# A change to a kernel

A Trainium2 kernel in Tile. Each change is traced through the code before it is run; then its result is given, and at the end why.

## The reference

~~~python
import math
import jax, jax.numpy as jnp
from jax import lax
import numpy as np
D_MODEL = 1024
BATCH = 1
SEQ = 512
DEPTH = 1
DEC_BATCH = 1
DEC_SEQ = 1024
PAST_LEN = 128
HEAD_DIM = 64
N_Q_HEADS = 8
N_KV_HEADS = 2
GROUP = N_Q_HEADS // N_KV_HEADS
ATTN_W = N_Q_HEADS * HEAD_DIM
KV_W = N_KV_HEADS * HEAD_DIM
POOL_WINDOWS = (2, 4, 8, 16)
POOL_CH = 128
POOL_W = POOL_CH * len(POOL_WINDOWS)
MIX_W = ATTN_W + POOL_W
IN_W = ATTN_W + 2 * KV_W + POOL_W
D_FF = 4 * D_MODEL
PLE_DIM = 256
GRID_W = 64
ROPE_THETA = 10000.0
ROPE_PAIRS = HEAD_DIM // 4
Q_BLOCK = 128
EPS = 1e-6
kernel_name = "hybrid_gqa_pool_encoder"
def _rmsnorm(x, g):
    xf = x.astype(jnp.float32)
    y = xf * lax.rsqrt(jnp.mean(xf * xf, axis=-1, keepdims=True) + EPS)
    return (y * g.astype(jnp.float32)).astype(x.dtype)
def _grid_angles(T):
    rows = T // GRID_W
    row = jnp.repeat(jnp.arange(rows, dtype=jnp.float32), GRID_W)
    col = jnp.tile(jnp.arange(GRID_W, dtype=jnp.float32), rows)
    inv_freq = ROPE_THETA ** (-jnp.arange(ROPE_PAIRS, dtype=jnp.float32) / ROPE_PAIRS)
    return row[:, None] * inv_freq[None, :], col[:, None] * inv_freq[None, :]
def _rope_half(x, ang):
    x1, x2 = x[..., :ROPE_PAIRS], x[..., ROPE_PAIRS:]
    c = jnp.cos(ang)[None, :, None, :]
    s = jnp.sin(ang)[None, :, None, :]
    return jnp.concatenate([x1 * c - x2 * s, x2 * c + x1 * s], axis=-1)
def _axial_rope(x, ang_row, ang_col):
    xf = x.astype(jnp.float32)
    half = HEAD_DIM // 2
    y = jnp.concatenate([_rope_half(xf[..., :half], ang_row),
                         _rope_half(xf[..., half:], ang_col)], axis=-1)
    return y.astype(x.dtype)
def _attention(q, k, v, q_g, k_g):
    B, T = q.shape[0], q.shape[1]
    ang_row, ang_col = _grid_angles(T)
    q = _axial_rope(_rmsnorm(q, q_g), ang_row, ang_col)
    k = _axial_rope(_rmsnorm(k, k_g), ang_row, ang_col)
    scale = 1.0 / math.sqrt(HEAD_DIM)
    nb = T // Q_BLOCK
    qb = q.reshape(B, nb, Q_BLOCK, N_KV_HEADS, GROUP, HEAD_DIM).transpose(1, 0, 2, 3, 4, 5)
    def block(qi):
        s = jnp.einsum('bqkgd,bskd->bkgqs', qi, k).astype(jnp.float32) * scale
        p = jax.nn.softmax(s, axis=-1).astype(v.dtype)
        return jnp.einsum('bkgqs,bskd->bqkgd', p, v)
    o = lax.map(block, qb)
    return o.transpose(1, 0, 2, 3, 4, 5).reshape(B, T, ATTN_W)
def _pool_mixer(u, w_pool, pool_scale):
    B, T, C = u.shape
    uf = u.astype(jnp.float32)
    cs = jnp.concatenate([jnp.zeros((B, 1, C), jnp.float32), jnp.cumsum(uf, axis=1)], axis=1)
    t = jnp.arange(T)
    outs = []
    for g, w in enumerate(POOL_WINDOWS):
        half = w // 2
        lo = jnp.clip(t - half, 0, T)
        hi = jnp.clip(t + half, 0, T)
        csg = cs[:, :, g * POOL_CH:(g + 1) * POOL_CH]
        win_sum = jnp.take(csg, hi, axis=1) - jnp.take(csg, lo, axis=1)
        mean = win_sum / (hi - lo).astype(jnp.float32)[None, :, None]
        outs.append(mean - uf[:, :, g * POOL_CH:(g + 1) * POOL_CH])
    d = jnp.stack(outs, axis=2).astype(u.dtype)
    y = jnp.einsum('btgc,gcd->btgd', d, w_pool).reshape(B, T, C)
    return y * pool_scale
def _layer(h, p_i, norm_mix_g, w_in, q_norm_g, k_norm_g, w_pool, pool_scale, w_out,
           norm_mlp_g, w_up, w_down, norm_ple_g, w_ple_gate, w_ple_proj):
    B, T, _ = h.shape
    a = _rmsnorm(h, norm_mix_g)
    z = a @ w_in
    q = z[..., :ATTN_W].reshape(B, T, N_Q_HEADS, HEAD_DIM)
    k = z[..., ATTN_W:ATTN_W + KV_W].reshape(B, T, N_KV_HEADS, HEAD_DIM)
    v = z[..., ATTN_W + KV_W:ATTN_W + 2 * KV_W].reshape(B, T, N_KV_HEADS, HEAD_DIM)
    u = z[..., ATTN_W + 2 * KV_W:]
    o_attn = _attention(q, k, v, q_norm_g, k_norm_g)
    o_pool = _pool_mixer(u, w_pool, pool_scale)
    h = h + jnp.concatenate([o_attn, o_pool], axis=-1) @ w_out
    m = _rmsnorm(h, norm_mlp_g)
    h = h + jnp.square(jax.nn.relu(m @ w_up)) @ w_down
    gate = jax.nn.sigmoid((_rmsnorm(h, norm_ple_g) @ w_ple_gate).astype(jnp.float32)).astype(h.dtype)
    h = h + gate * (p_i @ w_ple_proj)
    return h
def _trunk(x, p, norm_mix_g, w_in, q_norm_g, k_norm_g, w_pool, pool_scale, w_out,
           norm_mlp_g, w_up, w_down, norm_ple_g, w_ple_gate, w_ple_proj, final_norm_g):
    h = x
    for i in range(DEPTH):
        h = _layer(h, p[i], norm_mix_g[i], w_in[i], q_norm_g[i], k_norm_g[i], w_pool[i],
                   pool_scale[i], w_out[i], norm_mlp_g[i], w_up[i], w_down[i],
                   norm_ple_g[i], w_ple_gate[i], w_ple_proj[i])
    return _rmsnorm(h, final_norm_g)
def setup_inputs(seed: int = 0) -> dict:
    key = jax.random.key(seed)
    ks = jax.random.split(key, 20)
    f32 = jnp.float32
    def nrm(k, shape, scale):
        return jax.random.normal(k, shape, f32) * scale
    def gain(k, shape):
        return 1.0 + 0.05 * jax.random.normal(k, shape, f32)
    return {
        "x_prompt": nrm(ks[0], (BATCH, SEQ, D_MODEL), 1.0),
        "x_sample": nrm(ks[1], (DEC_BATCH, DEC_SEQ, D_MODEL), 1.0),
        "p_prompt": nrm(ks[2], (DEPTH, BATCH, SEQ, PLE_DIM), 1.0),
        "p_sample": nrm(ks[3], (DEPTH, DEC_BATCH, DEC_SEQ, PLE_DIM), 1.0),
        "norm_mix_g": gain(ks[4], (DEPTH, D_MODEL)),
        "w_in": nrm(ks[5], (DEPTH, D_MODEL, IN_W), D_MODEL ** -0.5),
        "q_norm_g": gain(ks[6], (DEPTH, HEAD_DIM)),
        "k_norm_g": gain(ks[7], (DEPTH, HEAD_DIM)),
        "w_pool": nrm(ks[8], (DEPTH, len(POOL_WINDOWS), POOL_CH, POOL_CH), POOL_CH ** -0.5),
        "pool_scale": gain(ks[9], (DEPTH, POOL_W)),
        "w_out": nrm(ks[10], (DEPTH, MIX_W, D_MODEL), MIX_W ** -0.5),
        "norm_mlp_g": gain(ks[11], (DEPTH, D_MODEL)),
        "w_up": nrm(ks[12], (DEPTH, D_MODEL, D_FF), D_MODEL ** -0.5),
        "w_down": nrm(ks[13], (DEPTH, D_FF, D_MODEL), D_FF ** -0.5),
        "norm_ple_g": gain(ks[14], (DEPTH, D_MODEL)),
        "w_ple_gate": nrm(ks[15], (DEPTH, D_MODEL, D_MODEL), D_MODEL ** -0.5),
        "w_ple_proj": nrm(ks[16], (DEPTH, PLE_DIM, D_MODEL), PLE_DIM ** -0.5),
        "final_norm_g": gain(ks[17], (D_MODEL,)),
    }
def reference(x_prompt, x_sample, p_prompt, p_sample, norm_mix_g, w_in, q_norm_g, k_norm_g,
              w_pool, pool_scale, w_out, norm_mlp_g, w_up, w_down, norm_ple_g, w_ple_gate,
              w_ple_proj, final_norm_g):
    y_prompt = _trunk(x_prompt, p_prompt, norm_mix_g, w_in, q_norm_g, k_norm_g, w_pool, pool_scale,
                      w_out, norm_mlp_g, w_up, w_down, norm_ple_g, w_ple_gate, w_ple_proj, final_norm_g)
    y_sample = _trunk(x_sample, p_sample, norm_mix_g, w_in, q_norm_g, k_norm_g, w_pool, pool_scale,
                      w_out, norm_mlp_g, w_up, w_down, norm_ple_g, w_ple_gate, w_ple_proj, final_norm_g)
    return (y_prompt, y_sample)
_drawn_inputs = setup_inputs
def setup_inputs(seed=0):
    import zlib
    import numpy as np
    out = dict(_drawn_inputs(seed))
    spreads = {}
    factors = {'q_norm_g': 8.0, 'k_norm_g': 8.0, 'norm_ple_g': 24.969}
    for name, (base, spread) in spreads.items():
        noise = np.random.default_rng([zlib.crc32(name.encode()), seed]).standard_normal(out[name].shape)
        drawn = base * np.exp(spread * noise) if base else spread * noise
        out[name] = __import__('jax').numpy.asarray(drawn.astype(out[name].dtype))
    for name, factor in factors.items():
        out[name] = (out[name] * factor).astype(out[name].dtype)
    return out
~~~

## The kernel

This version passes the check below. Parts that the changes do not touch are left out, as marked.

~~~python
import math
from collections import deque
from contextlib import ExitStack
import concourse.bass as bass
import concourse.tile as tile
from concourse import mybir
from concourse._compat import with_exitstack
F32 = mybir.dt.float32
F32R = mybir.dt.float32r
AF = mybir.ActivationFunctionType
ALU = mybir.AluOpType
AX = mybir.AxisListType
PSUM = bass.MemoryType.PSUM
DRAM = bass.MemoryType.DRAM
NOSYNC = mybir.DependencyInfo(mybir.DependencyClass.NoSync, mybir.DependencyReason.DATA)
P = 128
D = 1024
KD = D // P
EPS = 1e-6
NQ, NKV, HD = 8, 2, 64
NH = NQ + NKV
WINDOWS = (2, 4, 8, 16)
PAD = 8
SEQS = ((0, 8), (8, 4))
NT = 12
NF = 32
CH = 512
SLOT = 2 * (CH + 2 * PAD)
NSLOT = 49
@with_exitstack
def encoder_layer(ctx, tc, xT, xn, xr, pT, w1, w2, w_pool, w_out, w_up, w_down, w_gate, w_proj,
# ... lines 32 to 34 left out
    ve, sc, gp, sy = nc.vector, nc.scalar, nc.gpsimd, nc.sync
    class pe:
        @staticmethod
        def matmul(*a, **k):
            last_pe[0] = nc.tensor.matmul(*a, **k).ins
# ... lines 40 to 42 left out
    def load(dst, src):
        ins = sy.dma_start(dst, src).ins
        if last_pe[0] is not None:
            tc.add_manual_dep(ins, last_pe[0].name, NOSYNC, reason="not before its turn")
    def as32(ap):
        return ap.bitcast(F32)
    def flat(ap):
        return as32(ap).rearrange("p a b -> p (a b)" if len(ap.shape) == 3 else "p a b c -> p (a b c)")
    const = ctx.enter_context(tc.tile_pool(name="const", bufs=1))
    small = ctx.enter_context(tc.tile_pool(name="small", bufs=4))
    slots = ctx.enter_context(tc.tile_pool(name="slots", bufs=NSLOT))
    dram = ctx.enter_context(tc.tile_pool(name="dram", bufs=1, space=DRAM))
    pst = ctx.enter_context(tc.tile_pool(name="pst", bufs=2, space=PSUM))
    eng = mybir.EngineType
    ctx.enter_context(tc.manual_schedule(engines={eng.PE, eng.Activation, eng.DVE, eng.Pool}))
    def slot(shape, dt, name):
        n = math.prod(shape[1:])
        full = slots.tile([P, SLOT], dt, tag="s", name=name)
        v = full[:, 0:n]
        if len(shape) == 3:
            v = v.rearrange("p (a b) -> p a b", a=shape[1])
        elif len(shape) == 4:
            v = v.rearrange("p (a b c) -> p a b c", a=shape[1], b=shape[2])
        return v
    def tp_ps(name):
        return pst.tile([P, CH], F32, tag="tp", name=name)
    def psum_tags(**tags):
        pool = tc.alloc_tile_pool(name="ps_" + "_".join(tags), bufs=1, space=PSUM, reuse_waits="tile")
        def get(tag, name):
            return pool.tile([P, tags[tag][0] * CH], F32, tag=tag, name=name, bufs=tags[tag][1])
        return get, pool.release
    mhalf = const.tile([P, NH], F32, name="mhalf")
    gp.memset(mhalf, -0.5)
    def rstd_of(ss, eps, name, n=1):
        r = small.tile([P, NH], F32, tag="rstd", name=name, bufs=6)
# ... lines 78 to 80 left out
    def three(a, b):
        return ((a[0], b[0]), (a[0], b[1]), (a[1], b[0]))
    qs_d = [dram.tile([P, NQ * P], F32, name=f"qs_d{t}") for t in range(NT)]
    yT_d = [[dram.tile([P, D], F32, name=f"yT_d{c}_{g}") for g in range(4)] for c in range(3)]
    ps, ps_free = psum_tags(z=(3, 2))
    xt, W1, W2 = {}, {}, {}
    def load_x(t, parts=(slice(0, KD),)):
        raw = slot([P, KD, P], F32, f"xt{t}")
        for part in parts:
            load(raw[:, part], xT[t][:, part])
        return raw
    def split_x(t, raw, part=slice(0, KD)):
        if part.start == 0:
            xt[t] = [slot([P, KD, P], F32R, f"x{t}_{i}") for i in range(2)]
        hi, lo = (x[:, part] for x in xt[t])
        sc.copy(hi, raw[:, part])
        ve.tensor_tensor(lo, raw[:, part], as32(hi), op=ALU.subtract)
    def load_xn(t):
        nat = slot([P, D], F32, f"xn{t}")
        load(nat, xn[t * P:(t + 1) * P, :])
        return nat
    def stat_x(t, nat):
        ss = small.tile([P, 1], F32, tag="ss", name=f"ssx{t}")
        sc.activation(nat, nat, AF.Square, scale=1.0 / math.sqrt(D), accum_out=ss)
        rx[t] = rstd_of(ss, EPS, f"rx{t}")
    rx = {}
    w2raw = {}
    gmix_sb = const.tile([P, KD], F32, name="gmix_sb")
    def load_w(k):
        raw = slot([P, D], F32, f"w1r{k}")
# ... lines 111 to 133 left out
    for k in range(1, KD):
# ... lines 135 to 137 left out
        if k == 1:
            split_x(1, x1)
    n0, n1 = load_xn(0), load_xn(1)
    x2, n2 = load_x(2), load_xn(2)
    stat_x(0, n0)
    stat_x(1, n1)
    id_sb = const.tile([P, P], F32, name="id_sb")
    load(id_sb, ident)
    gple_sb = const.tile([P, KD], F32, name="gple_sb")
    load(gple_sb, g_ple)
    gmlp_sb = const.tile([P, KD], F32, name="gmlp_sb")
    load(gmlp_sb, g_mlp)
    gfin_sb = const.tile([P, KD], F32, name="gfin_sb")
    load(gfin_sb, g_fin)
    mean_sb = const.tile([P, P], F32R, name="mean_sb")
    gp.memset(as32(mean_sb), 1.0 / D)
    gp.tensor_scalar(mean_sb, as32(mean_sb), 1.0, 1.0, op0=ALU.mult, op1=ALU.mult)
    psc_sb = const.tile([P, 4], F32, name="psc_sb")
    load(psc_sb, p_scale)
    edge_sb = const.tile([P, 4, 2 * PAD], F32, name="edge_sb")
# ... lines 158 to 161 left out
    for nm, g in (("q", q_g), ("k", k_g)):
        graw = small.tile([P, HD], F32, tag="graw", name=f"g{nm}", bufs=2)
        load(graw, g)
        if nm == "k":
            gp.tensor_scalar(graw, graw, 8.0, None, op0=ALU.mult)
        tb = slot([P, 2, 8, HD], F32, f"tab{nm}")
        for i in range(2):
# ... lines 169 to 172 left out
            tab[nm, i] = tb[:, i]
    def transpose4(dst, src):
        for i in range(4):
            pe.transpose(dst[:, i * P:(i + 1) * P], src[:, i * P:(i + 1) * P], id_sb)
    zs = {}
    def mm_k(t, k):
        if k == 0:
            zs[t] = ps("z", f"z{t}")
        z = zs[t]
        for i, (x_, w_) in enumerate(((0, 0), (0, 1), (1, 0))):
            st, sp = (k == 0 and i == 0), (k == KD - 1 and i == 2)
            x = xt[t][x_][:, k, :]
            pe.matmul(z[:, 0:512], x, W1[k][w_][:, 0:512], start=st, stop=sp)
            pe.matmul(z[:, 512:1024], x, W1[k][w_][:, 512:1024], start=st, stop=sp)
            pe.matmul(z[:, 1024:1280], x, W2[k][w_], start=st, stop=sp)
    ks, vs, uT = {}, {}, {}
    def start_chunk(c):
        ks[c] = [slot([P, NKV, CH], F32R, f"ks{c}_{i}") for i in range(2)]
        vs[c] = slot([P, 4, NKV, P], F32R, f"vs{c}")
# ... lines 192 to 200 left out
    def evac(t, s):
        j = t - SEQS[s][0]
        c, b = t // 4, t % 4
        z = zs.pop(t)
        xt.pop(t)
        r = rx.pop(t)[:, 0:1]
        s1 = slot([P, D], F32, f"ea{t}")
        s2 = slot([P, D], F32, f"eb{t}")
        qz = s1[:, 0:NH * HD].rearrange("p (h d) -> p h d", h=NH)
        kd = s1[:, NH * HD:NH * HD + 256].rearrange("p (g e d) -> p g e d", g=NKV, e=2)
        un, qd = s2[:, 0:512], s2[:, 512:1024].rearrange("p (h d) -> p h d", h=NQ)
        sc.activation(un, z[:, 768:1280], AF.Copy, scale=r)
        sc.activation(s1[:, 0:NH * HD], z[:, 0:NH * HD], AF.Copy, scale=r)
        vsrc = z[:, 640:768].rearrange("p (g d) -> p g d", g=NKV)
        sc.activation(vs[c][:, b, :, 0:HD], vsrc, AF.Copy, scale=r)
        ve.scalar_tensor_tensor(vs[c][:, b, :, HD:P], vsrc, r, as32(vs[c][:, b, :, 0:HD]),
                                op0=ALU.mult, op1=ALU.subtract)
        a = slot([P, NH, HD], F32, f"ra{t}")
        ve.tensor_tensor(a, qz, qz, op=ALU.mult)
        hs = small.tile([P, NH], F32, tag="hs", name=f"hs{t}", bufs=2)
        ve.tensor_reduce(hs, a, axis=AX.X, op=ALU.add)
        hr = rstd_of(hs, HD * EPS, f"hr{t}", NH)
        ev[t] = (un, s2[:, 512:1024], s1[:, NH * HD:NH * HD + 256], (j, qz, a, qd, kd, hr))
    def rotary(t):
        j, qz, a, qd, kd, hr = ev[t][3]
        ve.tensor_tensor(qz, qz, hr.unsqueeze(2).to_broadcast([P, NH, HD]), op=ALU.mult)
        for dst, i in ((a, 0), (qz, 1)):
            ve.tensor_tensor(dst[:, 0:NQ], qz[:, 0:NQ],
                             tab["q", i][:, j, :].unsqueeze(1).to_broadcast([P, NQ, HD]), op=ALU.mult)
            ve.tensor_tensor(dst[:, NQ:NH], qz[:, NQ:NH],
                             tab["k", i][:, j, :].unsqueeze(1).to_broadcast([P, NKV, HD]), op=ALU.mult)
        ve.tensor_tensor(qd[:, :, 0:32], a[:, 0:NQ, 0:32], qz[:, 0:NQ, 32:64], op=ALU.subtract)
        ve.tensor_tensor(qd[:, :, 32:64], a[:, 0:NQ, 32:64], qz[:, 0:NQ, 0:32], op=ALU.add)
        def dup(ap):
            return ap.unsqueeze(2).to_broadcast([P, NKV, 2, 32])
        ve.tensor_tensor(kd[:, :, :, 0:32], dup(a[:, NQ:NH, 0:32]), dup(qz[:, NQ:NH, 32:64]), op=ALU.subtract)
        ve.tensor_tensor(kd[:, :, :, 32:64], dup(a[:, NQ:NH, 32:64]), dup(qz[:, NQ:NH, 0:32]), op=ALU.add)
    def turn_u(t):
        c, b = t // 4, t % 4
        if c not in uT:
            start_u(c)
        up = tp_ps(f"up{t}")
        transpose4(up, ev[t][0])
        upv = up.rearrange("p (i g t) -> p i g t", i=2, g=2)
        if t == 3:
            start_u(1)
        for i in range(2):
            sc.copy(uT[c][i][:, :, PAD + b * P:PAD + (b + 1) * P], upv[:, i])
            if t == 3:
                sc.copy(uT[1][i][:, :, 0:PAD], upv[:, i, :, P - PAD:P])
            if t == 4:
                sc.copy(uT[0][i][:, :, PAD + CH:], upv[:, i, :, 0:PAD])
    def turn_qk(t):
        c, b = t // 4, t % 4
        _, qd, kd, _ = ev.pop(t)
        qp = tp_ps(f"qp{t}")
        transpose4(qp, qd)
        kp = tp_ps(f"kp{t}")
        for i in range(NKV):
            pe.transpose(kp[:, i * P:(i + 1) * P], kd[:, i * P:(i + 1) * P], id_sb)
        qs = slot([P, 4, 2, P], F32R, f"qs{t}")
        qpv = qp.rearrange("p (i t) -> p i t", i=4)
        for e in range(2):
            h0, l0 = (0, HD) if e == 0 else (HD, 0)
            sc.copy(qs[h0:h0 + HD, :, e, :], qpv[h0:h0 + HD])
            ve.tensor_tensor(qs[l0:l0 + HD, :, e, :], qpv[h0:h0 + HD], as32(qs[h0:h0 + HD, :, e, :]),
                             op=ALU.subtract)
        sy.dma_start(qs_d[t], as32(qs).rearrange("p i e t -> p (i e t)"))
        kpv = kp[:, 0:NKV * P].rearrange("p (g t) -> p g t", g=NKV)
        kh, kl = ks[c]
        sc.copy(kh[:, :, b * P:(b + 1) * P], kpv)
        ve.tensor_tensor(kl[:, :, b * P:(b + 1) * P], kpv, as32(kh[:, :, b * P:(b + 1) * P]), op=ALU.subtract)
# ... lines 273 to 277 left out
    gp.tensor_tensor(wp[1], wpr, as32(wp[0]), op=ALU.subtract)
    def pool_window(c, g):
        w, W_ = WINDOWS[g], CH + 2 * PAD
        src = uT[c][g // 2][:, g % 2]
        ab = slot([P, 2, W_], F32, f"win{c}{g}")
        cur, oth = ab[:, 0], ab[:, 1]
        lo, hi, h = 1, W_, 1
        gp.tensor_tensor(cur[:, lo:hi], src[:, lo - 1:hi - 1], src[:, lo:hi], op=ALU.add)
        yield
        while 2 * h < w:
            lo, hi = lo + h, hi - h
            gp.tensor_tensor(oth[:, lo:hi], cur[:, lo - h:hi - h], cur[:, lo + h:hi + h], op=ALU.add)
            cur, oth, h = oth, cur, 2 * h
            yield
        for at, e, here in ((PAD, 0, c != 1), (PAD + CH - h, PAD, c != 0)):
            if here:
                gp.tensor_tensor(cur[:, at:at + h], cur[:, at:at + h], edge_sb[:, g, e:e + h], op=ALU.mult)
        dd = cur[:, PAD:PAD + CH]
        gp.tensor_scalar(dd, dd, 1.0 / w, 1.0, op0=ALU.mult, op1=ALU.mult)
        yield
        gp.tensor_tensor(dd, dd, src[:, PAD:PAD + CH], op=ALU.subtract)
        yield
        dhl = slot([P, 2, CH], F32R, f"dhl{c}{g}")
        gp.tensor_scalar(dhl[:, 0], dd, 1.0, 1.0, op0=ALU.mult, op1=ALU.mult)
        yield
        gp.tensor_tensor(dhl[:, 1], dd, as32(dhl[:, 0]), op=ALU.subtract)
        products.append((c, g, dhl))
    products, windows = [], deque()
    def pool_step():
        while windows:
            try:
                return next(windows[0])
            except StopIteration:
                windows.popleft()
                return
    def pool_product(c, g, dhl):
        py = tp_ps(f"py{c}{g}")
        for i, (w_, d_) in enumerate(three([w[:, g, :] for w in wp], [dhl[:, 0], dhl[:, 1]])):
            pe.matmul(py, w_, d_, start=i == 0, stop=i == 2)
        y = slot([P, 2, CH], F32R, f"y{c}{g}")
        sc.activation(y[:, 0], py, AF.Copy, scale=psc_sb[:, g:g + 1])
        ve.scalar_tensor_tensor(y[:, 1], py, psc_sb[:, g:g + 1], as32(y[:, 0]), op0=ALU.mult, op1=ALU.subtract)
        sy.dma_start(yT_d[c][g], flat(y))
    qsb = {}
    def load_q(t):
        qsb[t] = slot([P, NQ, P], F32R, f"qb{t}")
        load(as32(qsb[t]).rearrange("p h t -> p (h t)"), qs_d[t])
    start_chunk(0)
    mm_k(0, 0)
    for k in range(1, KD):
        mm_k(0, k)
        mm_k(1, k - 1)
    evac(0, 0)
    mm_k(1, KD - 1)
    evac(1, 0)
    split_x(2, x2)
    stat_x(2, n2)
    nxt = load_x(3), load_xn(3)
    rotary(0)
    for t in range(2, NT):
        if t % 4 == 0:
            start_chunk(t // 4)
        for k in range(KD):
            mm_k(t, k)
            if t == 2:
                if k == 0:
                    turn_u(0)
                if k == 3:
                    turn_qk(0)
            if k == 1:
                turn_u(t - 1)
            if k == 2 and t + 1 < NT:
                split_x(t + 1, nxt[0])
                stat_x(t + 1, nxt[1])
                if t + 2 < NT:
                    nxt = load_x(t + 2), load_xn(t + 2)
            if k == 3:
                rotary(t - 1)
            if k == 6:
                turn_qk(t - 1)
            if k == 2 and t in (5, 8):
                windows.extend(pool_window(t // 4 - 1, g) for g in range(4))
            if k == 4 and products:
                pool_product(*products.pop(0))
            if k > 1:
                pool_step()
            if t == NT - 1 and k == 5:
                load_q(0)
        evac(t, 0 if t < 8 else 1)
    ps_free()
    ps, ps_free = psum_tags(s=(2, 2), acc=(1, 2))
    fill = deque()
    WO = {}
    hT = {}
    def load_wo(k):
        WO[k] = slot([P, D], F32, f"wor{k}")
        load(WO[k], w_out[k * P:(k + 1) * P, :])
    def split_wo(k):
        raw, WO[k] = WO[k], [slot([P, D], F32R, f"wo{k}_{i}") for i in range(2)]
        sc.copy(WO[k][0], raw)
        gp.tensor_tensor(WO[k][1], raw, as32(WO[k][0]), op=ALU.subtract)
    class Unit:
        def __init__(self, s, t, g):
            self.s, self.t, self.g = s, t, g
            self.t0, self.n = SEQS[s]
            self.nc = self.n // 4
            self.id = f"{t}_{g}"
            self.sums = small.tile([P, 4, 2], F32, tag="sums", name=f"sums{self.id}", bufs=3)
            self.pr, self.S = {}, {}
            self.o = None
            self.pt = {}
        def score(self, j):
            hq, nch = self.g * 4 + j, self.nc
            S = ps("s", f"S{self.id}{j}")
            for c in range(nch):
                for i in range(2):
                    pe.matmul(S[:, c * CH:(c + 1) * CH], qsb[self.t][:, hq, :], ks[self.t0 // 4 + c][i][:, self.g, :],
                              start=i == 0, stop=i == 1)
            nm = small.tile([P, 1], F32, tag="nm", name=f"nm{self.id}{j}")
            ve.tensor_reduce(nm, S[:, :nch * CH], axis=AX.X, op=ALU.max, negate=True)
            self.S[j] = S, nm
        def soften(self, j):
            S, nm = self.S.pop(j)
            for c in range(self.nc):
                if j % 2 == 0:
                    self.pr[j // 2, c] = slot([P, 2, CH], F32, f"pr{self.id}{j}{c}")
                sc.activation(self.pr[j // 2, c][:, j % 2], S[:, c * CH:(c + 1) * CH], AF.Exp, bias=nm,
                              accum_out=self.sums[:, j, c:c + 1])
        def norm(self, j):
            rr = small.tile([P, 1], F32, tag="rr", name=f"rr{self.id}{j}")
# ... lines 408 to 425 left out
        def weigh(self, kt):
            if kt == 0:
                self.o = ps("acc", f"o{self.id}")
            v = vs[self.t0 // 4 + kt // 4][:, kt % 4, self.g, :]
            pt = self.pt.pop(kt)
            for i in range(2):
                pe.matmul(self.o, v, pt[:, i], start=kt == 0 and i == 0, stop=kt == self.n - 1 and i == 1)
            return kt == self.n - 1
# ... lines 434 to 443 left out
        def join(self):
# ... lines 445 to 448 left out
            sc.copy(ch, oc)
            gp.tensor_tensor(cl, oc, as32(ch), op=ALU.subtract)
            if g == NKV - 1 and b == 1:
                fill.extend(heads_out(p))
    cat, yb = {}, {}
    chores = deque()
    def wait(n):
        for _ in range(n):
            yield
    def step(n=1):
        while n and chores:
            try:
                next(chores[0])
                n -= 1
            except StopIteration:
                chores.popleft()
    def rsqrt_rows(parts, w, dst, name):
        n = w // P
        ss = tp_ps(f"ss{name}")
        for b in range(n):
            for i, part in enumerate(parts):
                pe.matmul(ss[:, b:b + 1], part[:, b * P:(b + 1) * P], as32(mean_sb[:, 0:1]),
                          start=i == 0, stop=i == len(parts) - 1)
        r = small.tile([P, 4], F32, tag="rs", name=f"rs{name}", bufs=2)
        ve.tensor_scalar(r[:, :n], ss[:, :n], EPS, None, op0=ALU.add)
        gp.tensor_tensor(r[:, :n], r[:, :n], mhalf[:, :n], op=ALU.pow)
        gp.tensor_scalar(r[:, :n], r[:, :n], float(D), None, op0=ALU.mult)
        rh = small.tile([P, 2, 4], F32R, tag="rh", name=f"rh{name}", bufs=2)
        gp.tensor_scalar(rh[:, 0, :n], r[:, :n], 1.0, 1.0, op0=ALU.mult, op1=ALU.mult)
        gp.tensor_tensor(rh[:, 1, :n], r[:, :n], as32(rh[:, 0, :n]), op=ALU.subtract)
        dg = slot([P, 2, w], F32R, f"dg{name}")
        for i, e in ((0, ve), (1, ve)):
            e.tensor_tensor(dg[:, i].rearrange("p (a b) -> p a b", a=n), id_sb.unsqueeze(1).to_broadcast([P, n, P]),
                            as32(rh[:, i, :n]).unsqueeze(2).to_broadcast([P, n, P]), op=ALU.mult)
        yield from wait(3)
        bc = tp_ps(f"bc{name}")
        for i in range(2):
            pe.matmul(bc[:, :w], mean_sb, dg[:, i], start=i == 0, stop=i == 1)
        sc.copy(dst, bc[:, :w])
        yield
    bcs = {}
    w_d = [dram.tile([P, CH], F32, name=f"w_d{c}") for c in range(3)]
    def squares(c, nm, out, e):
        acc = slot([P, 2, CH], F32, f"sq{nm}{c}")
        sc.activation(acc, hT[c][0], AF.Square)
        yield
        for a in range(1, 4):
            sq = slot([P, 2, CH], F32, f"sq{nm}{c}{a}")
            sc.activation(sq, hT[c][a], AF.Square)
            e.tensor_tensor(acc, acc, sq, op=ALU.add)
            yield
        e.tensor_tensor(acc[:, 0], acc[:, 0], acc[:, 1], op=ALU.add)
        out.append(acc)
    def prep(c):
        for a in range(4):
            for i in range(2):
                mT[c, i, a] = slot([P, 2, CH], F32R, f"m{c}_{i}_{a}")
            hi, lo = mT[c, 0, a], mT[c, 1, a]
            for e in range(2):
                g = gmlp_sb[:, 2 * a + e:2 * a + e + 1]
                sc.activation(hi[:, e], hT[c][a][:, e], AF.Copy, scale=g)
                ve.scalar_tensor_tensor(lo[:, e], hT[c][a][:, e], g, as32(hi[:, e]), op0=ALU.mult, op1=ALU.subtract)
            yield
    def mean_square(c):
        out = []
        yield from squares(c, "m", out, gp)
        acc = out[0]
        sh = slot([P, 2, CH], F32R, f"sh{c}")
        sc.copy(sh[:, 0], acc[:, 0])
        gp.tensor_tensor(sh[:, 1], acc[:, 0], as32(sh[:, 0]), op=ALU.subtract)
        yield
        yield
        bc = tp_ps(f"w{c}")
        for i in range(2):
            pe.matmul(bc, mean_sb, sh[:, i], start=i == 0, stop=i == 1)
        ve.tensor_scalar(acc[:, 0], bc, EPS, None, op0=ALU.add)
        ws[c] = acc[:, 0]
        yield
    def raise_h(c):
        for a in range(4):
            ve.tensor_tensor(hT[c][a], hT[c][a], ws[c].unsqueeze(1).to_broadcast([P, 2, CH]), op=ALU.mult)
            yield
        raised.add(c)
    def invert(c):
        for b in range(4):
            w = ws[c][:, b * P:(b + 1) * P]
            ve.reciprocal(w, w)
            yield
        sy.dma_start(w_d[c], ws[c])
        yield
    def lower_h(c, e):
        for a in range(4):
            e.tensor_tensor(hT[c][a], hT[c][a], ws[c].unsqueeze(1).to_broadcast([P, 2, CH]), op=ALU.mult)
            yield
    def stat_g(c, e):
        out = []
        yield from squares(c, "g", out, e)
        yield from wait(2)
        acc = out[0]
        yield from rsqrt_rows([acc[:, 0]], CH, acc[:, 1], f"g{c}")
        bcs[c] = acc[:, 1]
    mT, ws, raised = {}, {}, set()
    def load_pool(c):
        yb[c] = [slot([P, 2, CH], F32R, f"yb{c}{g}") for g in range(4)]
        for g in range(4):
            load(flat(yb[c][g]), yT_d[c][g])
    def load_h(c, a):
        hT.setdefault(c, {})[a] = slot([P, 2, CH], F32, f"h{c}{a}")
        load(hT[c][a], xr[c, a])
    def pool_out(c):
        st = {}
        def piece(d, q):
            def go():
                h = hT[c][d // 2][:, d % 2]
                if q == 0:
                    st[d] = ps("acc", f"pp{c}{d}")
                    if d % 2 == 0 and d < KD - 2:
                        load_h(c, d // 2 + 1)
                for g in (2 * q, 2 * q + 1):
# ... lines 568 to 572 left out
            return go
        return [piece(d, q) for d in range(KD) for q in range(2)]
    def heads_out(p):
        c, sl = p // 2, slice(p % 2 * 2 * P, (p % 2 + 1) * 2 * P)
        def piece(d):
            def go():
                h = hT[c][d // 2][:, d % 2, sl]
                po = ps("s" if p == 5 and d % 2 else "acc", f"po{p}{d}")[:, 0:2 * P]
                for k in range(4):
                    ws = [w[:, d * P:(d + 1) * P] for w in WO[k]]
                    for i, (w_, x_) in enumerate(three(ws, [x[:, k, :] for x in cat[p]])):
                        pe.matmul(po, w_, x_, start=k == 0 and i == 0, stop=k == 3 and i == 2)
                ve.tensor_tensor(h, po, h, op=ALU.add)
                if d == KD - 1 and p % 2 and c < 2:
                    chores.append(mean_square(c))
                if d == KD - 1 and p == 5:
                    chores.extend((prep(2), mean_square(2), raise_h(2), invert(0), invert(1), invert(2)))
            return go
        return [piece(d) for d in range(KD)]
    WM, rr_ = {}, {}
    def mt(c, i, k):
        return mT[c, i, k // 2][:, k % 2, :]
    def load_mlp(f):
        W = []
        for nm, src in (("u", w_up[f]), ("d", w_down[f * P:(f + 1) * P, :])):
            raw = slot([P, D], F32, f"w{nm}r{f}")
            load(raw, src)
            W.append(raw)
        WM[f] = W
    units = [(s, t, g) for s in range(2) for t in range(SEQS[s][0], sum(SEQS[s])) for g in range(NKV)]
    kv_d = [dram.tile([P, D], F32, name=f"kv_d{i}") for i in range(3)]
    def store_kv():
        for d_, x in zip(kv_d, (*ks.pop(2), vs.pop(2))):
            sy.dma_start(d_, flat(x))
    def load_k():
# ... lines 608 to 613 left out
    def product():
        pool_product(*products.pop(0))
    first_prompt = 4 * NKV * SEQS[0][1]
    extras = {1: (lambda: turn_u(NT - 1),), 3: (lambda: rotary(NT - 1),), 8: (lambda: turn_qk(NT - 1), store_kv),
              first_prompt - 2: (load_k,), first_prompt: (load_v,)}
    for k in range(4, 8):
        load_wo(k)
    load_pool(0)
    load_h(0, 0)
    def also(*acts):
        return lambda: [act() for act in acts]
    wo_in = [also(lambda: [load_wo(k) for k in range(4)])] + [lambda k=k: split_wo(k) for k in range(4)]
    wo_back = [also(lambda: [load_wo(k) for k in range(4, 8)], lambda: load_pool(2), lambda: load_h(2, 0))]
    wo_back += [lambda k=k: split_wo(k) for k in range(4, 8)]
    pool1 = pool_out(1)
    pool0 = pool_out(0)
    pool0[12] = also(pool0[12], lambda: load_pool(1), lambda: load_h(1, 0))
    fill.extend(pool0 + pool1 + wo_in)
    windows.extend(pool_window(2, g) for g in range(4))
    CHORES = {95: prep(0)}
    WO_BACK, WO_SPLIT = 71, {0: 4, 1: 5, 2: 6, 3: 7}
    turning, lag, last, done = [], [], None, []
    for at in range(4 * len(units) + 6):
        idx, j = divmod(at, 4)
        if j == 0:
            cur = Unit(*units[idx]) if idx < len(units) else None
            if cur and cur.g == 0 and cur.t + 1 < NT:
                load_q(cur.t + 1)
        if at in CHORES:
            chores.append(CHORES[at])
        if at == 97:
            load_mlp(0)
        if at == WO_BACK:
            fill.extend(wo_back)
            fill.extend(pool_out(2))
        for un_ in done:
            un_.finish()
        joining = done
        if last:
            last[0].soften(last[1])
        fresh = turning.pop(0) if turning else []
        if cur:
            cur.score(j)
        if last:
            last[0].norm(last[1])
            if last[1] == 3:
                n = last[0].n
                turning += [[(last[0], kt) for kt in range(i * n // 4, (i + 1) * n // 4)] for i in range(4)]
        filled = bool(fill) and at >= 4
        if filled:
            done = [un_ for un_, kt in lag if un_.weigh(kt)]
        for un_, kt in fresh:
            un_.turn(kt)
        for un_, kt in fresh:
            un_.split(kt)
        for un_ in joining:
            un_.join()
        if not filled:
            done = [un_ for un_, kt in lag if un_.weigh(kt)]
        if at >= 4:
            for _ in range(1 if cur else 2):
                if fill:
                    fill.popleft()()
        lag = fresh
        last = (cur, j) if cur else None
        for go in extras.get(at, ()):
            go()
        if at in WO_SPLIT:
            split_wo(WO_SPLIT[at])
        if at > 3:
            if products:
                pool_product(*products.pop(0))
            pool_step()
            step()
    for un_ in done:
        un_.finish()
        un_.join()
    def split_mlp(f):
        for i, nm in enumerate("ud"):
            raw = WM[f][i]
            hl = [slot([P, D], F32R, f"w{nm}{i}_{f}") for i in range(2)]
            sc.copy(hl[0], raw)
            gp.tensor_tensor(hl[1], raw, as32(hl[0]), op=ALU.subtract)
            WM[f][i] = hl
    def up(f, c, hooked=False):
# ... lines 699 to 705 left out
        a = small.tile([P, CH], F32, tag="ra", name=f"ra{f}{c}", bufs=1)
# ... lines 707 to 709 left out
        gp.tensor_tensor(a, a, a, op=ALU.mult)
        rr_[f, c] = r
        low.append(lambda: ve.tensor_tensor(r[:, 1], a, as32(r[:, 0]), op=ALU.subtract))
    def down_part(f, c, a, pd, first, last):
        r = rr_[f, c]
        for e in range(2):
# ... lines 716 to 728 left out
    def down2(f, c, ahead=1):
        pds = {}
        for a in range(ahead):
            pds[a] = ps("d", f"pd{f}{c}{a}")
            down_part(f, c, a, pds[a], True, False)
        while low:
            low.popleft()()
        for a in range(4):
            if a not in pds:
                pds[a] = ps("d", f"pd{f}{c}{a}")
                down_part(f, c, a, pds[a], True, False)
            step()
            down_part(f + 1, c, a, pds[a], False, True)
            down_add(c, a, pds[a])
            step()
    low = deque()
    split_mlp(0)
    load_mlp(1)
    chores.extend((prep(1), raise_h(0), raise_h(1)))
    while fill:
        fill.popleft()()
        if len(fill) < 8:
            step()
    ps_free()
    ps, ps_free = psum_tags(d=(2, 3))
    split_mlp(1)
    WG, WP, gin = {}, {}, {}
# ... lines 756 to 758 left out
    def split_g(k):
        raw, WG[k] = WG[k], [slot([P, D], F32R, f"wg{k}_{i}") for i in range(2)]
        g = gple_sb[:, k:k + 1]
        sc.activation(WG[k][0], raw, AF.Copy, scale=g)
        ve.scalar_tensor_tensor(WG[k][1], raw, g, as32(WG[k][0]), op0=ALU.mult, op1=ALU.subtract)
# ... lines 764 to 767 left out
        raw, WP[k] = WP[k], [slot([P, D], F32R, f"wpj{k}_{i}") for i in range(2)]
        sc.copy(WP[k][0], raw)
        gp.tensor_tensor(WP[k][1], raw, as32(WP[k][0]), op=ALU.subtract)
# ... lines 771 to 793 left out
    LF = NF - 1
# ... lines 795 to 845 left out
    ps, ps_free = psum_tags(g=(1, 6))
    def gate(c, o, w, d, sq):
        cols, tok = slice(d * P, (d + 1) * P), slice(o, o + w)
        a, e = divmod(d, 2)
        pj = ps("g", f"pj{c}{o}{d}")[:, :w]
        for k in range(2):
            ws = [x[:, cols] for x in WP[k]]
            for i, (w_, x_) in enumerate(three(ws, [x[:, k, tok] for x in gin[c, "p"]])):
                pe.matmul(pj, w_, x_, start=k == 0 and i == 0, stop=k == 1 and i == 2)
        step()
        pg = ps("g", f"pg{c}{o}{d}")[:, :w]
        for k in range(KD):
            ws = [x[:, cols] for x in WG[k]]
            for i, (w_, x_) in enumerate(three(ws, [x[:, k % 2, tok] for x in gin[c, "h"][k // 2]])):
                pe.matmul(pg, w_, x_, start=k == 0 and i == 0, stop=k == KD - 1 and i == 2)
            if k == 3:
                step()
        if d == 0:
            while c not in bcs:
                step()
        if d == KD - 1 and c < 2 and o == 0:
            for _ in gate_in(c + 1, ve):
                pass
        s = slot([P, w], F32, f"s{c}{o}{d}")
        h = hT[c][a][:, e, tok]
        ve.tensor_tensor(s, pg, bcs[c][:, tok], op=ALU.mult)
        sc.activation(s, s, AF.Sigmoid)
        ve.tensor_tensor(s, pj, s, op=ALU.mult)
        ve.tensor_tensor(h, h, s, op=ALU.add)
        sc.activation(s, h, AF.Square)
        if d == 0:
            sq.append(s)
        elif d < KD - 1 or o == 0:
            gp.tensor_tensor(sq[0], sq[0], s, op=ALU.add)
        else:
            sq.append(s)
    def finish(c, o, w, sq):
        tok = slice(o, o + w)
        if c < 2 or o == 0:
            yield from wait(3)
        r = slot([P, w], F32, f"fr{c}{o}")
        yield from rsqrt_rows(sq, w, r, f"f{c}{o}")
        for a in range(4):
            for e in range(2):
                h = hT[c][a][:, e, tok]
                ve.scalar_tensor_tensor(h, h, gfin_sb[:, 2 * a + e:2 * a + e + 1], r, op0=ALU.mult, op1=ALU.mult)
            sy.dma_start(y_out[c, a][:, :, tok], hT[c][a][:, :, tok])
            yield
    groups = ((0, 0, CH), (1, 0, CH), (2, 0, CH // 2), (2, CH // 2, CH // 2))
    for c, o, w in groups:
        sq = []
        for d in range(KD):
            if d == 6 and c < 2:
                load_pp(c + 1)
            gate(c, o, w, d, sq)
        if c == 0:
            chores.extend((lower_w(2), lower_h(2, ve), stat_g(2, ve)))
        chores.append(finish(c, o, w, sq))
    while chores:
        step()
    ps_free()
_OUTS = [((3, 4, P, 2, CH), "float32")]
# ... lines 908 to 921 left out
    def rows(g):
        return np.broadcast_to(g, (P, g.shape[-1]))
# ... lines 924 to 950 left out
def kernel(**inputs):
# ... lines 952 to 958 left out
    for name, a in _layout(inputs).items():
        a = _np.ascontiguousarray(a)
        arrays[f"in_{name}_dram"] = a
        args.append(nc.dram_tensor(f"in_{name}_dram", a.shape, _mybir.dt.from_np(a.dtype), kind="ExternalInput").ap())
    for i, (shape, dtype) in enumerate(_OUTS):
        dt = _mybir.dt.from_np(_np.dtype(dtype))
        args.append(nc.dram_tensor(f"out_{i}_dram", shape, dt, kind="ExternalOutput").ap())
# ... lines 966 to 970 left out
~~~

## The check

Each version is built for the chip and then run in the instruction-level simulator with its race detector on. The run must end, and the outputs must be finite and agree with the reference within bounds. A version can fail by a data race, a semaphore race, a deadlock, NaN or inf, wrong values, a read of memory that it has not written, or a refusal by the build. The simulator fills memory that was never written with NaN and refuses most reads of bytes that still belong to an earlier tile. Tile gives a tile its slot at its first write; tiles of one tag take their slots in the order in which the code first writes them, while other ready work may be reordered; a deadlock over slots is found when the kernel is built. The race detector takes semaphore waits and drains, with what follows from them, as order. Queue order serves between TensorE's matmuls and transposes, except in the row-tile case below; on another engine it does not order a compute instruction's write after an earlier compute instruction's read, whatever the distance. It also counts as data races, when nothing orders them, two engines on one PSUM bank and 32-partition quadrant, reads included; two matmuls from different row tiles of one tiling mode into one bank and quadrant; and two Pool instructions in which different Q7 cores both read or both write the same 16 partitions, the cores being counted from each operand's start partition. A wait on an engine's compute instruction covers its earlier compute instructions. Most reads of SBUF or PSUM bytes last written under another tensor's name are refused, padding included.

## Change 1, to the kernel above

~~~diff
--- before.py
+++ after.py
@@ -149,9 +149,9 @@
     load(gmlp_sb, g_mlp)
     gfin_sb = const.tile([P, KD], F32, name="gfin_sb")
     load(gfin_sb, g_fin)
-    mean_sb = const.tile([P, P], F32R, name="mean_sb")
-    gp.memset(as32(mean_sb), 1.0 / D)
-    gp.tensor_scalar(mean_sb, as32(mean_sb), 1.0, 1.0, op0=ALU.mult, op1=ALU.mult)
+    ones_sb = const.tile([P, P], F32R, name="ones_sb")
+    gp.memset(as32(ones_sb), 1.0)
+    gp.tensor_scalar(ones_sb, as32(ones_sb), 1.0, 1.0, op0=ALU.mult, op1=ALU.mult)
     psc_sb = const.tile([P, 4], F32, name="psc_sb")
     load(psc_sb, p_scale)
     edge_sb = const.tile([P, 4, 2 * PAD], F32, name="edge_sb")
@@ -322,60 +322,16 @@
     def load_q(t):
         qsb[t] = slot([P, NQ, P], F32R, f"qb{t}")
         load(as32(qsb[t]).rearrange("p h t -> p (h t)"), qs_d[t])
-    start_chunk(0)
-    mm_k(0, 0)
-    for k in range(1, KD):
-        mm_k(0, k)
-        mm_k(1, k - 1)
-    evac(0, 0)
-    mm_k(1, KD - 1)
-    evac(1, 0)
-    split_x(2, x2)
-    stat_x(2, n2)
-    nxt = load_x(3), load_xn(3)
-    rotary(0)
-    for t in range(2, NT):
-        if t % 4 == 0:
-            start_chunk(t // 4)
-        for k in range(KD):
-            mm_k(t, k)
-            if t == 2:
-                if k == 0:
-                    turn_u(0)
-                if k == 3:
-                    turn_qk(0)
-            if k == 1:
-                turn_u(t - 1)
-            if k == 2 and t + 1 < NT:
-                split_x(t + 1, nxt[0])
-                stat_x(t + 1, nxt[1])
-                if t + 2 < NT:
-                    nxt = load_x(t + 2), load_xn(t + 2)
-            if k == 3:
-                rotary(t - 1)
-            if k == 6:
-                turn_qk(t - 1)
-            if k == 2 and t in (5, 8):
-                windows.extend(pool_window(t // 4 - 1, g) for g in range(4))
-            if k == 4 and products:
-                pool_product(*products.pop(0))
-            if k > 1:
-                pool_step()
-            if t == NT - 1 and k == 5:
-                load_q(0)
-        evac(t, 0 if t < 8 else 1)
-    ps_free()
-    ps, ps_free = psum_tags(s=(2, 2), acc=(1, 2))
     fill = deque()
     WO = {}
     hT = {}
     def load_wo(k):
         WO[k] = slot([P, D], F32, f"wor{k}")
         load(WO[k], w_out[k * P:(k + 1) * P, :])
-    def split_wo(k):
+    def split_wo(k, e=ve):
         raw, WO[k] = WO[k], [slot([P, D], F32R, f"wo{k}_{i}") for i in range(2)]
         sc.copy(WO[k][0], raw)
-        gp.tensor_tensor(WO[k][1], raw, as32(WO[k][0]), op=ALU.subtract)
+        e.tensor_tensor(WO[k][1], raw, as32(WO[k][0]), op=ALU.subtract)
     class Unit:
         def __init__(self, s, t, g):
             self.s, self.t, self.g = s, t, g
@@ -386,9 +342,9 @@
             self.pr, self.S = {}, {}
             self.o = None
             self.pt = {}
-        def score(self, j):
+        def score(self, j, tag="s"):
             hq, nch = self.g * 4 + j, self.nc
-            S = ps("s", f"S{self.id}{j}")
+            S = ps(tag, f"S{self.id}{j}")
             for c in range(nch):
                 for i in range(2):
                     pe.matmul(S[:, c * CH:(c + 1) * CH], qsb[self.t][:, hq, :], ks[self.t0 // 4 + c][i][:, self.g, :],
@@ -462,30 +418,35 @@
                 n -= 1
             except StopIteration:
                 chores.popleft()
-    def rsqrt_rows(parts, w, dst, name):
+    def rsqrt_rows(parts, w, name):
         n = w // P
         ss = tp_ps(f"ss{name}")
         for b in range(n):
             for i, part in enumerate(parts):
-                pe.matmul(ss[:, b:b + 1], part[:, b * P:(b + 1) * P], as32(mean_sb[:, 0:1]),
+                pe.matmul(ss[:, b:b + 1], part[:, b * P:(b + 1) * P], as32(ones_sb[:, 0:1]),
                           start=i == 0, stop=i == len(parts) - 1)
         r = small.tile([P, 4], F32, tag="rs", name=f"rs{name}", bufs=2)
-        ve.tensor_scalar(r[:, :n], ss[:, :n], EPS, None, op0=ALU.add)
+        ve.tensor_scalar(r[:, :n], ss[:, :n], 1.0 / D, EPS, op0=ALU.mult, op1=ALU.add)
         gp.tensor_tensor(r[:, :n], r[:, :n], mhalf[:, :n], op=ALU.pow)
-        gp.tensor_scalar(r[:, :n], r[:, :n], float(D), None, op0=ALU.mult)
+        spread = [P, n, P]
+        bc = tp_ps(f"bc{name}")
+        if len(parts) > 1:
+            dg = slot([P, w], F32, f"dg{name}")
+            ve.tensor_tensor(dg.rearrange("p (a b) -> p a b", a=n), id_sb.unsqueeze(1).to_broadcast(spread),
+                             r[:, :n].unsqueeze(2).to_broadcast(spread), op=ALU.mult)
+            pe.matmul(bc[:, :w], as32(ones_sb), dg, start=True, stop=True)
+            return bc[:, :w]
         rh = small.tile([P, 2, 4], F32R, tag="rh", name=f"rh{name}", bufs=2)
         gp.tensor_scalar(rh[:, 0, :n], r[:, :n], 1.0, 1.0, op0=ALU.mult, op1=ALU.mult)
         gp.tensor_tensor(rh[:, 1, :n], r[:, :n], as32(rh[:, 0, :n]), op=ALU.subtract)
         dg = slot([P, 2, w], F32R, f"dg{name}")
-        for i, e in ((0, ve), (1, ve)):
-            e.tensor_tensor(dg[:, i].rearrange("p (a b) -> p a b", a=n), id_sb.unsqueeze(1).to_broadcast([P, n, P]),
-                            as32(rh[:, i, :n]).unsqueeze(2).to_broadcast([P, n, P]), op=ALU.mult)
+        for i in range(2):
+            ve.tensor_tensor(dg[:, i].rearrange("p (a b) -> p a b", a=n), id_sb.unsqueeze(1).to_broadcast(spread),
+                             as32(rh[:, i, :n]).unsqueeze(2).to_broadcast(spread), op=ALU.mult)
         yield from wait(3)
-        bc = tp_ps(f"bc{name}")
         for i in range(2):
-            pe.matmul(bc[:, :w], mean_sb, dg[:, i], start=i == 0, stop=i == 1)
-        sc.copy(dst, bc[:, :w])
-        yield
+            pe.matmul(bc[:, :w], ones_sb, dg[:, i], start=i == 0, stop=i == 1)
+        return bc[:, :w]
     bcs = {}
     w_d = [dram.tile([P, CH], F32, name=f"w_d{c}") for c in range(3)]
     def squares(c, nm, out, e):
@@ -516,12 +477,11 @@
         sh = slot([P, 2, CH], F32R, f"sh{c}")
         sc.copy(sh[:, 0], acc[:, 0])
         gp.tensor_tensor(sh[:, 1], acc[:, 0], as32(sh[:, 0]), op=ALU.subtract)
-        yield
-        yield
+        yield from wait(3)
         bc = tp_ps(f"w{c}")
         for i in range(2):
-            pe.matmul(bc, mean_sb, sh[:, i], start=i == 0, stop=i == 1)
-        ve.tensor_scalar(acc[:, 0], bc, EPS, None, op0=ALU.add)
+            pe.matmul(bc, ones_sb, sh[:, i], start=i == 0, stop=i == 1)
+        ve.tensor_scalar(acc[:, 0], bc, 1.0 / D, EPS, op0=ALU.mult, op1=ALU.add)
         ws[c] = acc[:, 0]
         yield
     def raise_h(c):
@@ -545,8 +505,10 @@
         yield from squares(c, "g", out, e)
         yield from wait(2)
         acc = out[0]
-        yield from rsqrt_rows([acc[:, 0]], CH, acc[:, 1], f"g{c}")
+        bc = yield from rsqrt_rows([acc[:, 0]], CH, f"g{c}")
+        sc.copy(acc[:, 1], bc)
         bcs[c] = acc[:, 1]
+        yield
     mT, ws, raised = {}, {}, set()
     def load_pool(c):
         yb[c] = [slot([P, 2, CH], F32R, f"yb{c}{g}") for g in range(4)]
@@ -586,7 +548,7 @@
                 if d == KD - 1 and p % 2 and c < 2:
                     chores.append(mean_square(c))
                 if d == KD - 1 and p == 5:
-                    chores.extend((prep(2), mean_square(2), raise_h(2), invert(0), invert(1), invert(2)))
+                    chores.extend((prep(2), mean_square(2), raise_h(1), raise_h(2), invert(0), invert(1), invert(2)))
             return go
         return [piece(d) for d in range(KD)]
     WM, rr_ = {}, {}
@@ -599,6 +561,59 @@
             load(raw, src)
             W.append(raw)
         WM[f] = W
+    unit = Unit(0, 0, 0)
+    first = {1: (lambda: unit.score(0, "z"),), 2: (lambda: load_wo(4),), 3: (lambda: load_wo(5),),
+             4: (lambda: unit.soften(0), lambda: load_wo(6)),
+             5: (lambda: unit.norm(0), lambda: load_wo(7)),
+             6: (lambda: unit.score(1, "z"), lambda: split_wo(4), lambda: load_h(0, 0)),
+             7: (lambda: load_pool(0), lambda: split_wo(5))}
+    start_chunk(0)
+    mm_k(0, 0)
+    for k in range(1, KD):
+        mm_k(0, k)
+        mm_k(1, k - 1)
+    evac(0, 0)
+    mm_k(1, KD - 1)
+    evac(1, 0)
+    split_x(2, x2)
+    stat_x(2, n2)
+    nxt = load_x(3), load_xn(3)
+    rotary(0)
+    for t in range(2, NT):
+        if t % 4 == 0:
+            start_chunk(t // 4)
+        for k in range(KD):
+            mm_k(t, k)
+            if t == 2:
+                if k == 0:
+                    turn_u(0)
+                if k == 3:
+                    turn_qk(0)
+            if k == 1:
+                turn_u(t - 1)
+            if k == 2 and t + 1 < NT:
+                split_x(t + 1, nxt[0])
+                stat_x(t + 1, nxt[1])
+                if t + 2 < NT:
+                    nxt = load_x(t + 2), load_xn(t + 2)
+            if k == 3:
+                rotary(t - 1)
+            if k == 6:
+                turn_qk(t - 1)
+            if k == 2 and t in (5, 8):
+                windows.extend(pool_window(t // 4 - 1, g) for g in range(4))
+            if k == 4 and products:
+                pool_product(*products.pop(0))
+            if k > 1 or t > 5:
+                pool_step()
+            if (t, k) == (NT - 2, 6):
+                load_q(0)
+            if t == NT - 1:
+                for go in first.get(k, ()):
+                    go()
+        evac(t, 0 if t < 8 else 1)
+    ps_free()
+    ps, ps_free = psum_tags(s=(2, 2), acc=(1, 2))
     units = [(s, t, g) for s in range(2) for t in range(SEQS[s][0], sum(SEQS[s])) for g in range(NKV)]
     kv_d = [dram.tile([P, D], F32, name=f"kv_d{i}") for i in range(3)]
     def store_kv():
@@ -614,12 +629,8 @@
     def product():
         pool_product(*products.pop(0))
     first_prompt = 4 * NKV * SEQS[0][1]
-    extras = {1: (lambda: turn_u(NT - 1),), 3: (lambda: rotary(NT - 1),), 8: (lambda: turn_qk(NT - 1), store_kv),
+    extras = {3: (lambda: turn_u(NT - 1),), 5: (lambda: rotary(NT - 1),), 10: (lambda: turn_qk(NT - 1), store_kv),
               first_prompt - 2: (load_k,), first_prompt: (load_v,)}
-    for k in range(4, 8):
-        load_wo(k)
-    load_pool(0)
-    load_h(0, 0)
     def also(*acts):
         return lambda: [act() for act in acts]
     wo_in = [also(lambda: [load_wo(k) for k in range(4)])] + [lambda k=k: split_wo(k) for k in range(4)]
@@ -627,13 +638,15 @@
     wo_back += [lambda k=k: split_wo(k) for k in range(4, 8)]
     pool1 = pool_out(1)
     pool0 = pool_out(0)
-    pool0[12] = also(pool0[12], lambda: load_pool(1), lambda: load_h(1, 0))
+    pool0[15] = also(pool0[15], lambda: load_pool(1), lambda: load_h(1, 0))
     fill.extend(pool0 + pool1 + wo_in)
     windows.extend(pool_window(2, g) for g in range(4))
     CHORES = {95: prep(0)}
-    WO_BACK, WO_SPLIT = 71, {0: 4, 1: 5, 2: 6, 3: 7}
-    turning, lag, last, done = [], [], None, []
-    for at in range(4 * len(units) + 6):
+    WO_BACK, WO_SPLIT = 71, {2: 6, 3: 7}
+    turning, lag, done = [], [], []
+    cur, last = unit, (unit, 1)
+    load_q(1)
+    for at in range(2, 4 * len(units) + 6):
         idx, j = divmod(at, 4)
         if j == 0:
             cur = Unit(*units[idx]) if idx < len(units) else None
@@ -659,7 +672,7 @@
             if last[1] == 3:
                 n = last[0].n
                 turning += [[(last[0], kt) for kt in range(i * n // 4, (i + 1) * n // 4)] for i in range(4)]
-        filled = bool(fill) and at >= 4
+        filled = bool(fill) and at >= 3
         if filled:
             done = [un_ for un_, kt in lag if un_.weigh(kt)]
         for un_, kt in fresh:
@@ -670,8 +683,8 @@
             un_.join()
         if not filled:
             done = [un_ for un_, kt in lag if un_.weigh(kt)]
-        if at >= 4:
-            for _ in range(1 if cur else 2):
+        if at >= 3:
+            for _ in range(2 if 3 < at < 9 or not cur else 1):
                 if fill:
                     fill.popleft()()
         lag = fresh
@@ -744,7 +757,7 @@
     low = deque()
     split_mlp(0)
     load_mlp(1)
-    chores.extend((prep(1), raise_h(0), raise_h(1)))
+    chores.extend((prep(1), raise_h(0)))
     while fill:
         fill.popleft()()
         if len(fill) < 8:
@@ -858,7 +871,7 @@
             ws = [x[:, cols] for x in WG[k]]
             for i, (w_, x_) in enumerate(three(ws, [x[:, k % 2, tok] for x in gin[c, "h"][k // 2]])):
                 pe.matmul(pg, w_, x_, start=k == 0 and i == 0, stop=k == KD - 1 and i == 2)
-            if k == 3:
+            if k in ((3,), (2, 5), (3,))[c]:
                 step()
         if d == 0:
             while c not in bcs:
@@ -879,16 +892,24 @@
             gp.tensor_tensor(sq[0], sq[0], s, op=ALU.add)
         else:
             sq.append(s)
+            for a in (2, 3):
+                h = hT[c][a][:, 1, tok]
+                sc.activation(h, h, AF.Copy, scale=gfin_sb[:, 2 * a + 1:2 * a + 2])
     def finish(c, o, w, sq):
-        tok = slice(o, o + w)
-        if c < 2 or o == 0:
+        tok, final = slice(o, o + w), c == 2 and o > 0
+        gains = [gfin_sb[:, d:d + 1] for d in range(KD)]
+        if not final:
             yield from wait(3)
+        bc = yield from rsqrt_rows(sq, w, f"f{c}{o}")
         r = slot([P, w], F32, f"fr{c}{o}")
-        yield from rsqrt_rows(sq, w, r, f"f{c}{o}")
+        sc.copy(r, bc)
         for a in range(4):
             for e in range(2):
                 h = hT[c][a][:, e, tok]
-                ve.scalar_tensor_tensor(h, h, gfin_sb[:, 2 * a + e:2 * a + e + 1], r, op0=ALU.mult, op1=ALU.mult)
+                if final and a > 1 and e:
+                    gp.tensor_tensor(h, h, r, op=ALU.mult)
+                else:
+                    ve.scalar_tensor_tensor(h, h, gains[2 * a + e], bc if final else r, op0=ALU.mult, op1=ALU.mult)
             sy.dma_start(y_out[c, a][:, :, tok], hT[c][a][:, :, tok])
             yield
     groups = ((0, 0, CH), (1, 0, CH), (2, 0, CH // 2), (2, CH // 2, CH // 2))
~~~

### Trace

1. The diff, hunk by hunk.
- `mean_sb` (1/D) becomes `ones_sb` (1.0), same [128,128] F32R const tile.
- The projection loop moves below the definitions. `split_wo` subtracts on VectorE, and `score` takes a tag.
- `rsqrt_rows` returns a PSUM `bc` (tag "tp") and gains an F32 branch for two parts.
- `mean_square` waits 3 and scales by 1/D, `stat_g` copies `bc` itself, and `raise_h(1)` moves behind `mean_square(2)`.
- `first` runs loads, two scores into tag "z", `soften(0)`, `norm(0)` and two splits inside t=11. Windows step more often and `load_q(0)` moves to (10,6).
- `extras`, `pool0[15]`, `WO_SPLIT` and the loop start (`range(2, ...)`) change, and `fill` drains earlier.
- `gate` steps more for c=1 and pre-scales two h halves. `finish` uses `bc` directly and Pool for the last group.

2. Names and definitions. `hT`, `yb`, `WO`, `load_pool`, `load_h`, `split_wo` and `Unit` are all defined before the moved loop runs. `e=ve` binds at definition, after `ve` exists. No printed line keeps `mean_sb`; `gate_in` and others are left out.

3. Constants. Old: ss = sum/D, then +EPS, power -0.5, times D, broadcast by 1/D. New: ss = sum, `1.0 / D, EPS` with mult then add, power -0.5, broadcast by 1. The value is the same. In `mean_square` the sum comes through `ones_sb` and is scaled on evacuation, also the same. `ones_sb` is written by memset and then rewritten through the F32R view before use.

4. Generator form. The two-part branch returns before any yield, but `yield from wait(3)` still makes the function a generator, so `bc = yield from ...` receives the AP. `tp_ps(f"bc{name}")` is now called before the wait, but the slot comes at the first write, after the three yields, as before. Closed.

5. Products and windows. Window steps number 5, 6, 7 and 8 for g = 0..3, so 26 per chunk. Calls are 6 at t=5 and 8 for each of t=6..11, giving 54, at least 52. Chunk 0 finishes at (8,3). Products pop at k=4: t6 g0, t7 g1, t8 g2, t9 g3, t10 and t11 chunk 1 g0 and g1. `load_pool(0)` at (11,7) therefore finds all of `yT_d[0]` stored. Chunk 1 g2 and g3 pop at 4 and 5. `fill` pops index 0 at 3, indices 1 to 10 at 4..8, 11 at 9 and 15 at 13, where `load_pool(1)` reads. All are written by then. Chunk 2 windows first step at 4, after `turn_u(11)` at 3.

6. WO order. WO[4] and WO[5] split at (11,6) and (11,7), WO[6] at 2 and WO[7] at 3. The bodies of `pool_out` are partly left out. The visible `for g in (2 * q, 2 * q + 1)` gives g 0,1 to piece 0 at 3 and g 2,3 to piece 1 at 4. With WO[4+g] assumed, each split is ahead of its reader. `hT[0][0]` is loaded at (11,6).

7. Score before the loop. `unit.score(0, "z")` at (11,1) reads `qsb[0]`, loaded at (10,6) from `qs_d[0]`, and `ks[0]`, `ks[1]`, complete after `turn_qk(7)` in t=8. "z" has two tiles of three banks: z11 holds one, and z10 was fully read by evac(10). S0 takes z10's slot and S1 at k=6 needs it again. `soften(0)` at k=4 is the last reader on ScalarE and depends on nothing later. No cycle.

8. Does S1 outlive its pool? `ps_free()` is called while `soften(1)` has not been issued. The new pool's "s" tile overlaps the old banks. At loop index 2 `last[0].soften(last[1])` runs first and `cur.score(2)` after, so the read precedes the first overlapping write in code order. The pool is opened with `reuse_waits="tile"`, and a tile's release depends on its accessors. Whether the builder accepts an access issued after the pool's release is not settled by any printed line. This stays open; no failure follows from the code itself.

9. Loop bookkeeping. At 2, `last=(unit,1)`, cur=unit, j=2: soften(1), score(2), norm(1). At 3: soften(2), score(3), norm(2), then one fill piece. At 4 unit 1 begins and unit 0's norm(3) fills `turning`. `load_q(1)` is issued before the loop, replacing the one skipped at 0; at 8 `load_q(2)` follows. Consistent.

10. Slots (49). At t=11 each `mm_k(11,k)` is the last use of W1[k], freeing two slots per k, while `first` adds one or a few. At (11,7), taking W2 as four slots: W1 2, W2 4, tables 2, ks/vs 9, wp 1, uT 2, dhl 2, WO 6, q 1, pr 2, xt 2, evac 3, yb 4, h 1, y 1 = 42. At 10: ks/vs 9, uT 2, wp 1, s1/s2 2, window, dhl and y 3, yb 4, h 4, WO 8, q 2, pr 6, pt 4, qs 1, ob 1, cat 2 = 49. This is tight, with `split_w` and `turn` left out, but not over 49.

11. Raise order. `chores` is FIFO. `prep(1), raise_h(0)` are appended before the `while fill` loop. The last unit's scores end at index 95, its weigh ends at 101 and its join comes after the loop, so heads_out(5) runs in that `while fill`. Its last piece appends raise_h(1) behind prep(1). `ws[1]` was set by an earlier chore. The consumer of `raised` is left out; raise_h(2) was already this late.

12. Final group. At d=7 with o=256 ScalarE reads h for Square into `s`, then scales h for a=2,3, e=1. The squares of d=5 and d=7 are already taken unscaled. `finish` then multiplies exactly those halves by `r` on Pool, in SBUF, and the other six by gain and `bc`. Each h gets its gain once. The read-then-write of h on ScalarE is a dependency that the framework tracks.

13. PSUM in the final group. ScalarE's `sc.copy(r, bc)` and VectorE's reads of `bc` touch one bank. The Trainium skill's PSUM page counts read against read as a collision. Both go through one tensor, whose same-bank pairs on two engines are serialized. VectorE has one PSUM input there (`bc`) with h in SBUF, which is legal. The F32 matmul takes `as32(ones_sb)` and an F32 `dg`, 256 columns in one bank.

14. Weighing. No certain fault emerged. The riskiest new access is S1's read after `ps_free()`, ordered by the tile's release, which depends on its accessors. Next is slot pressure near index 10. The forecast is a pass, with the pool release as the main doubt.

Verdict before the run: it passes the check (chance of passing: 69 in 100).

### Result

The version passed the check.

## Why change 1 passed

A near version produced NaN or inf:

~~~text
NonfiniteError: yT_d1_3_92 has 131072 nan elements, 100%
~~~

From that version to this one:

~~~diff
--- before.py
+++ after.py
@@ -605,5 +605,5 @@
             if k == 4 and products:
                 pool_product(*products.pop(0))
-            if k > 1:
+            if k > 1 or t > 5:
                 pool_step()
             if (t, k) == (NT - 2, 6):
@@ -639,5 +639,5 @@
     pool1 = pool_out(1)
     pool0 = pool_out(0)
-    pool0[12] = also(pool0[12], lambda: load_pool(1), lambda: load_h(1, 0))
+    pool0[15] = also(pool0[15], lambda: load_pool(1), lambda: load_h(1, 0))
     fill.extend(pool0 + pool1 + wo_in)
     windows.extend(pool_window(2, g) for g in range(4))
~~~

The place most easily broken is `load_pool(1)`, which reads `yT_d[1][g]`. Tile orders that load only after stores already issued in the code.

The near version makes 6 window steps per tile from t=5 to 11, 42 in all. Chunk 0 needs 5+6+7+8 = 26, so chunk 1 enters the attention loop with 16 of its 26 done. One step per index from 4 ends g=3 at index 13, and `pool_product` stores it at 14. The `fill` deque reaches `pool0[12]` at index 10, so the load is issued four indices before the store. It reads NaN-filled DRAM. The message names that tensor, `yT_d1_3`, at 100%; g=2 was stored at 6.

With `if k > 1 or t > 5:` there are 54 calls. Chunk 1's g=3 ends at (11,5) and is stored at index 5, while `pool0[15]` loads at 13. By this count the stepping line alone suffices, and the move to 15 alone does not, since 13 precedes 14; neither is run separately. In the earlier passing kernel the slower pace of `fill` protected the same lines: one piece per index from 4, so `pool0[12]` came at 16.

The deciding rule, no read before the issued write, comes from the check's NaN fill, the message and the code.

On a chip. No chip run of this version is shown, and a pass in the simulator leaves that open.

The trace in hindsight. The forecast was right. Step 5 decided it: its 54 calls, the pops of chunk 1's g2 and g3 at 4 and 5, and the load at 13 all recount correctly. It did not single this out as the riskiest place, and step 14 ranked the score across `ps_free()` first. Step 6 rests on the left-out body of `pool_out` ("assumed"), step 10 on left-out `split_w` and `turn`, with W2 guessed as four slots, and step 11 leaves the consumer of `raised` unseen. The pass settles the open doubt of step 8 for build and simulator, and shows that the 49 slots do not deadlock.

To carry over. When a change advances a consumer queue such as `fill` past a DRAM round trip, count the generator steps and the one-per-trip product pops up to each store, and compare that index with the index of the load.
